# A change to a kernel

A Trainium2 kernel in Tile for eight cores. Each change is traced through the code before it is run; then its result is given, and at the end why.

## The inputs

From the reference program:

~~~python
D_MODEL = 1024
BATCH = 1
SEQ = 512
DEPTH = 1
CONV_DIM = 512
CONV_WIDTH = 31
GLA_HEADS = 4
GLA_DK = 128
GLA_DV = 256
GLA_LOWRANK = 16
GLA_TAU = 16.0
GLA_CHUNK = 64
QK_DIM = GLA_HEADS * GLA_DK
V_DIM = GLA_HEADS * GLA_DV
N_BRANCH = 2
N_GROUPS = 4
EXPERTS_PER_GROUP = 8
N_EXPERTS = N_GROUPS * EXPERTS_PER_GROUP
TOP_K = 2
D_EXPERT = 512
EPS = 1e-6
N_MOD = 6
IN_SIZES = (2 * CONV_DIM, QK_DIM, QK_DIM, V_DIM, V_DIM, GLA_LOWRANK, N_BRANCH * D_MODEL)
IN_DIM = 2 * CONV_DIM + 2 * QK_DIM + 2 * V_DIM + GLA_LOWRANK + N_BRANCH * D_MODEL
kernel_name = "hybrid_conv_gla_hmoe_adaln_block"
_drawn_inputs = setup_float32
def setup_float32(seed: int = 0) -> dict:
    key = jax.random.key(0)
    ks = jax.random.split(key, 32)
    f32 = jnp.float32
    L, D = DEPTH, D_MODEL
    def nrm(k, shape, scale):
        return jax.random.normal(k, shape, f32) * scale
    def gain(k, shape):
        return 1.0 + 0.05 * jax.random.normal(k, shape, f32)
    return {
        "x": jax.random.normal(ks[0], (BATCH, SEQ, D), f32),
        "c": jax.random.normal(ks[1], (BATCH, D), f32),
        "w_ada": nrm(ks[2], (L, D, N_MOD * D), 0.5 * D ** -0.5),
        "b_ada": nrm(ks[3], (L, N_MOD * D), 0.02),
        "g_norm1": gain(ks[4], (L, D)),
        "w_in": nrm(ks[5], (L, D, IN_DIM), D ** -0.5),
        "w_dw": nrm(ks[6], (L, CONV_WIDTH, 1, CONV_DIM), CONV_WIDTH ** -0.5),
        "b_dw": nrm(ks[7], (L, CONV_DIM), 0.02),
        "g_conv_ln": gain(ks[8], (L, CONV_DIM)),
        "b_conv_ln": nrm(ks[9], (L, CONV_DIM), 0.02),
        "w_conv_pw": nrm(ks[10], (L, CONV_DIM, D), CONV_DIM ** -0.5),
        "b_conv_pw": nrm(ks[11], (L, D), 0.02),
        "w_a2": nrm(ks[12], (L, GLA_LOWRANK, QK_DIM), GLA_LOWRANK ** -0.5),
        "b_a2": nrm(ks[13], (L, QK_DIM), 0.02),
        "g_gla_norm": gain(ks[14], (L, V_DIM)),
        "w_gla_o": nrm(ks[15], (L, V_DIM, D), V_DIM ** -0.5),
        "w_out": nrm(ks[16], (L, D, D), D ** -0.5),
        "g_norm2": gain(ks[17], (L, D)),
        "w_router_g": nrm(ks[18], (L, D, N_GROUPS), D ** -0.5),
        "b_router_g": nrm(ks[19], (L, N_GROUPS), 0.01),
        "w_router_e": nrm(ks[20], (L, D, N_EXPERTS), D ** -0.5),
        "b_router_e": nrm(ks[21], (L, N_EXPERTS), 0.01),
        "w1": nrm(ks[22], (L, N_EXPERTS, D, D_EXPERT), D ** -0.5),
        "w3": nrm(ks[23], (L, N_EXPERTS, D, D_EXPERT), D ** -0.5),
        "w2": nrm(ks[24], (L, N_EXPERTS, D_EXPERT, D), D_EXPERT ** -0.5),
        "w_ada_f": nrm(ks[25], (D, 2 * D), 0.5 * D ** -0.5),
        "b_ada_f": nrm(ks[26], (2 * D,), 0.02),
        "g_final": gain(ks[27], (D,)),
    }
def setup_float32(seed=0):
    import zlib
    import numpy as np
    out = dict(_drawn_inputs(seed))
    spreads = {}
    factors = {'b_ada': 3.148,
     'g_norm1': 4.174,
     'b_dw': 8.0,
     'g_conv_ln': 6.823,
     'b_conv_ln': 23.778,
     'b_conv_pw': 23.677,
     'b_a2': 8.0,
     'g_gla_norm': 7.477,
     'g_norm2': 3.353,
     'b_router_g': 8.0,
     'b_router_e': 31.064}
    for name, (base, spread) in spreads.items():
        noise = np.random.default_rng([zlib.crc32(name.encode()), seed]).standard_normal(out[name].shape)
        drawn = base * np.exp(spread * noise) if base else spread * noise
        out[name] = __import__('jax').numpy.asarray(drawn.astype(out[name].dtype))
    for name, factor in factors.items():
        out[name] = (out[name] * factor).astype(out[name].dtype)
    return out
def setup_inputs():
    return {k: jnp.asarray(v).astype(jnp.bfloat16) for k, v in setup_float32(0).items()}
~~~

## The kernel

This version passes the check below. Parts that the changes do not touch are left out, as marked.

~~~python
import numpy as np
import concourse.bass as bass
import concourse.tile as tile
from concourse import mybir
F32, F16, BF = mybir.dt.float32, mybir.dt.float16, mybir.dt.bfloat16
AF = mybir.ActivationFunctionType
OP = mybir.AluOpType
G8 = [list(range(8))]
ALL = ("core_a", "core_b", "hbm")
D, S, CAP = 1024, 512, 64
EPS = 1e-6
def input_shard_spec():
# ... lines 13 to 30 left out
def _pack(cols, dt):
    off, parts, o = {}, [], 0
    for k, v in cols.items():
        off[k] = (o, v.shape[1])
        o += v.shape[1]
        parts.append(v)
    return np.concatenate(parts, 1).astype(dt), off
def _consts():
    i = np.arange(128)
    r, c = i[:, None], i[None, :]
    sel = np.zeros((128, 4))
    sel[np.arange(32), np.arange(32) % 4] = 1
    selv = np.zeros((128, 12))
    for p in range(96):
        j, g = p % 12 // 3, p % 3
        selv[p, 4 * g + j] = 1
    sst = np.zeros((128, 2))
    sst[np.arange(16), np.arange(16) % 2] = 1
    a = {
        "ident": np.eye(128),
        "triu": (r <= c) * (-1 / 16.0),
        "rev": (r > c) * (-1 / 16.0),
# ... lines 53 to 59 stand in the diff
        "pos": np.tile((np.arange(64)[:, None] < np.arange(64)[None, :]) * 1.0, (2, 2)),
        "iota": np.tile(np.arange(1, CAP + 1)[None, :], (128, 1)),
# ... lines 62 to 70 stand in the diff
    def __init__(self, eng, tc):
        self._e, self._tc = eng, tc
    def __getattr__(self, n):
        f = getattr(self._e, n)
        def g(*a, **k):
            r = f(*a, **k)
            if hasattr(r, "ins"):
                self._tc.keep_in_program_order(r)
            return r
        return g
def kernel(tc: tile.TileContext, ins: dict, outs: list) -> None:
    nc = tc.nc
    V, A, T, P, SP = (Pin(e, tc) for e in (nc.vector, nc.scalar, nc.tensor, nc.gpsimd, nc.sync))
    out = outs[0]
    (cA_, oA), (cB_, oB) = _consts()
    cAd = nc.inline_tensor(cA_, name="cAd")
    cBd = nc.inline_tensor(cB_, name="cBd")
    pid = nc.sync.partition_id()
    head = pid // 2
    oth = head * 4 + 1 - pid
    with (
        tc.sbuf_pool(name="sb", bufs=1) as sb,
        tc.psum_pool(name="ps", bufs=1) as pp,
        nc.allow_non_contiguous_dma(reason="small vectors and column slices"),
        nc.allow_low_precision(reason="fp16 operands"),
    ):
# ... lines 97 to 103 stand in the diff
        def ld(out_, in_, window=4):
            r_ = SP.dma_start(out=out_, in_=in_)
            if window and len(loads) >= window:
                tc.add_manual_dep(r_.ins, loads[-window].ins.name, mybir.DependencyInfo(mybir.DependencyClass.Sync, mybir.DependencyReason.DATA), reason="paced")
            loads.append(r_)
            return r_
        modr = t([32, 512], F32, "modr")
        modr2 = t([96, 512], F32, "modr2")
        lnr = t([16, 512], F16, "lnr")
        oga = t([128, 8, 512], F16, "oga")
        ogr = oga[:]
        yr = [oga[:, 4 * i:4 * i + 4].rearrange("p a (b f) -> p (a b) f", b=2).bitcast(BF) for i in range(2)]
        zall = t([128, 8, 512], F16, "zall")
        u2r = zall[:]
        fr = [zall[:, 4 * i:4 * i + 4].rearrange("p a (b f) -> p (a b) f", b=2).bitcast(BF) for i in range(2)]
        mTr = t([128, 8, 64], F16, "mTr")
        cbr = t([128, 8, 4], F32, "cbr")
        shared = [modr, modr2, lnr, oga, zall, mTr, cbr]
        cA = t(list(cA_.shape), F16, "cA")
        cB = t(list(cB_.shape), F32, "cB")
        kA = {k: cA[:, o:o + n] for k, (o, n) in oA.items()}
        kB = {k: cB[:, o:o + n] for k, (o, n) in oB.items()}
        ident, ones = kA["ident"], kA["ones"]
        x_sb = t([128, 4, 1024], BF, "x_sb", tag="w1_2")
        csb = t([128, 1], BF, "csb")
        wa1 = t([128, 2048], BF, "wa1", tag="w3_3")
        b16 = t([20, 512], BF, "b16")
# ... lines 131 to 147 stand in the diff
        wqk = t([128, 8, 256], BF, "wqk", tag="w2_1")
        wv = t([128, 8, 256], BF, "wv", tag="w3_1")
# ... lines 150 to 170 stand in the diff
        def gather(dst, src, pat):
            s = next(sems)
            inc = cc.remote_dma_broadcast_einops(dst, src, remote_sem=s, repeat=pat)
            cc.wait_inc(s, inc, acquire=[dst])
        def a2a(dst, src, pat):
# ... lines 176 to 189 stand in the diff
        V.tensor_scalar(out=ch[:], in0=csb[:], scalar1=0.5, scalar2=None, op0=OP.mult)
        ca = t([128, 1], F32, "ca")
        V.scalar_tensor_tensor(out=ca[:], in0=th[:], scalar=1.0, in1=ch[:], op0=OP.add, op1=OP.mult)
        ca32 = t([128, 32], F16, "ca32")
        V.tensor_copy(out=ca32[:], in_=ca[:].to_broadcast([128, 32]))
        ARS = AF.Abs_reciprocal_sqrt
        def mod_partial(wt, dst):
            pm = ps([128, 512], name="pm")
# ... lines 198 to 231 stand in the diff
            T.matmul(pmod[:, i, :], lhsT=b16[0:4, 128 * i:128 * i + 128], rhs=ident[0:4, 0:4], start=False, stop=True)
        A1 = t([128, 8], F32, "A1")
        sh1 = t([128, 8], F32, "sh1")
        pv = pmod.rearrange("p i j -> p j i")
# ... lines 236 to 247 stand in the diff
        wgo = t([128, 8, 128], BF, "wgo")
        xo = t([128, 512], BF, "xo")
        wr = t([128, 8, 36], BF, "wr")
        brr = t([1, 36], BF, "brr")
        wa2x = t([128, 4096], BF, "wa2x", tag="w2_3")
        waf = t([128, 2048], BF, "waf", tag="w3_2")
        wo = [t([128, 4, 1024], BF, f"wo{i}", tag=["w2_2", "w3_3"][i]) for i in range(2)]
        w1t = [t([128, 8, 512], BF, f"w1_{e}") for e in range(2)]
        w3t = [t([128, 8, 512], BF, "w3_0"), None]
        w2t = [None] * 4
        def ld1(tile_, w, e):
            src = ins[w][0, e].rearrange("(k p) f -> p k f", p=128)
            n = src.shape[1] // 4
            for j in range(4):
                ld(tile_[:, n * j:n * j + n], src[:, n * j:n * j + n])
        for j in range(4):
            ld(wa2x[:, 1024 * j:1024 * j + 1024], ins["w_ada"][0, :, 2048 + 1024 * j:3072 + 1024 * j])
        for j in range(2):
            ld(waf[:, 1024 * j:1024 * j + 1024], ins["w_ada_f"][:, 1024 * j:1024 * j + 1024])
        ld(b16[12:16, :], ins["b_ada_f"].rearrange("(k f) -> k f", f=512))
        ld(b16[16:18, :], ins["g_norm2"].rearrange("o (k f) -> (o k) f", f=512))
        ld(b16[18:20, :], ins["g_final"].rearrange("(k f) -> k f", f=512))
        ld(wpw[:], ins["w_conv_pw"][0].rearrange("(r p) f -> p r f", p=64))
        ld(wgo[:], ins["w_gla_o"][0].rearrange("(r p) f -> p r f", p=128))
        for i in range(2):
            for j in range(2):
                ld(wo[i][:, 2 * j:2 * j + 2], ins["w_out"][0, 512 * i + 256 * j:512 * i + 256 * j + 256, :].rearrange("(k p) f -> p k f", p=128))
        for hf in range(2):
            ld(xo[64 * hf:64 * hf + 64, :], ins["x"][0, bass.ds(pid * 64, 64), 512 * hf:512 * hf + 512])
        ld(wr[:, :, 0:4], ins["w_router_g"][0].rearrange("(k p) f -> p k f", p=128))
        ld(wr[:, :, 4:36], ins["w_router_e"][0].rearrange("(k p) f -> p k f", p=128))
        ld(brr[:, 0:4], ins["b_router_g"][:, :])
        ld(brr[:, 4:36], ins["b_router_e"][:, :])
# ... lines 281 to 283 left out
        w3t[1] = t([128, 8, 512], BF, "w3_1b", tag="w3_1")
        ld1(w3t[1], "w3", 1)
        w2t[0] = t([128, 4, 1024], BF, "w2_0b", tag="w2_0")
        ld1(w2t[0], "w2", 0)
        w2t[1] = t([128, 4, 1024], BF, "w2_1b", tag="w2_1")
        ld1(w2t[1], "w2", 1)
        w1t.append(t([128, 8, 512], BF, "w1_2b", tag="w1_2"))
        ld1(w1t[2], "w1", 2)
        w3t.append(t([128, 8, 512], BF, "w3_2b", tag="w3_2"))
        ld1(w3t[2], "w3", 2)
        w1t.append(t([128, 8, 512], BF, "w1_3b", tag="w1_3"))
        ld1(w1t[3], "w1", 3)
        w3t.append(t([128, 8, 512], BF, "w3_3b", tag="w3_3"))
        ld1(w3t[3], "w3", 3)
        w2t[2] = t([128, 4, 1024], BF, "w2_2b", tag="w2_2")
# ... lines 299 to 309 stand in the diff
                T.matmul(pa[32 * j:32 * j + 32, :], lhsT=wa1p[:, 2 * j + kk, :], rhs=uT[:, 2 * j + kk], start=(kk == 0), stop=(kk == 1), tile_position=(0, 32 * j))
# ... lines 311 to 323 stand in the diff
            T.matmul(pb[:, i], lhsT=ls[:, i], rhs=kA["triu"], start=True, stop=True)
        prv = ps([128, 3, 128], name="prv")
        for i in range(3):
            T.matmul(prv[:, i], lhsT=kA["rev"], rhs=ls[:, i], start=True, stop=True)
        bc = tmp("bc")[:].rearrange("p (c i) -> p c i", c=4)
        e1 = tmp("e1")[:].rearrange("p (c i) -> p c i", c=4)
        e2 = tmp("e2")[:].rearrange("p (c i) -> p c i", c=4)
        qe = t([128, 4, 128], F32, "qe")
        ke = t([128, 4, 128], F32, "ke")
        pq3, pk3 = pq.rearrange("p (c i) -> p c i", c=4), pk.rearrange("p (c i) -> p c i", c=4)
        em = t([128, 2, 4], F32, "em")
        bsm = t([128, 4, 1], F32, "bsm")
        V.tensor_copy(out=bsm[:], in_=pb[:, :, 63:64])
# ... lines 337 to 385 stand in the diff
        A.activation(out=Ts[0], in_=pu[:, 0], func=AF.Copy, scale=emm[:, 1:2])
        u0 = tmp("u0")[:, 0:256]
        V.tensor_copy(out=u0, in_=pu[:, 0])
        V.scalar_tensor_tensor(out=Ss[:, 0], in0=u0, scalar=eml[:, 1:2], in1=pu[:, 1], op0=OP.mult, op1=OP.add)
# ... lines 390 to 400 stand in the diff
            for i in range(4):
# ... lines 402 to 444 stand in the diff
        A.copy(out=mu[:], in_=plm[:])
# ... lines 446 to 452 stand in the diff
        zn = tmp("zn", 64, F16)
        V.tensor_tensor(out=zn[:], in0=zc[:], in1=mu[:], op=OP.subtract)
        V.tensor_tensor(out=zn[:], in0=zn[:], in1=rl[:], op=OP.mult)
# ... lines 456 to 517 stand in the diff
        def rms_rows(src, name):
            sq = t([128, 1], F32, "sq" + name)
            A.activation(out=junk2[:, 0:512], in_=src, func=AF.Square, accum_out=sq[:])
# ... lines 521 to 527 stand in the diff
        rs2 = rms_rows(h[:], "2")
        table(AF.Exp)
        V.tensor_tensor(out=hs[:], in0=h[:], in1=vecs["sc2"][:], op=OP.mult)
        V.scalar_tensor_tensor(out=u2[:], in0=hs[:], scalar=rs2[:], in1=vecs["sh2"][:], op0=OP.mult, op1=OP.add)
        gather(u2r, u2[:], "R p f -> S p R f")
        put = ps([128, 4, 128], F16, name="put")
        for j in range(4):
            T.transpose(put[:, j], u2[:, 128 * j:128 * j + 128], ident)
        u2T = t([128, 4, 128], F16, "u2T")
        V.tensor_copy(out=u2T[:], in_=put[:])
        pl_ = ps([128, 36], name="plg")
        for k in range(8):
            for half in range(2):
                T.matmul(pl_[64 * half:64 * half + 64, :], lhsT=u2T[:, k % 4, 64 * (k // 4):64 * (k // 4) + 64], rhs=wr[:, k, :], start=(k == 0), stop=False, tile_position=(0, 64 * half))
        for half in range(2):
            T.matmul(pl_[64 * half:64 * half + 64, :], lhsT=ones[0:1, 0:64], rhs=brr[:], start=False, stop=True, tile_position=(0, 64 * half))
        lg = t([128, 36], F32, "lg")
        V.tensor_copy(out=lg[:], in_=pl_[:])
        gm = t([128, 8], F32, "gm")
        V.tensor_reduce(out=gm[:, 0:1], in_=lg[:, 0:4], axis=mybir.AxisListType.X, op=OP.max)
        V.tensor_scalar(out=gm[:, 1:2], in0=gm[:, 0:1], scalar1=-1.0, scalar2=None, op0=OP.mult)
        eg = t([128, 4], F32, "eg")
        A.activation(out=eg[:], in_=lg[:, 0:4], func=AF.Exp, bias=gm[:, 1:2], accum_out=gm[:, 2:3])
        bigm = t([128, 4], F32, "bigm")
        V.tensor_scalar(out=bigm[:], in0=lg[:, 0:4], scalar1=gm[:, 0:1], scalar2=-1e30, op0=OP.is_lt, op1=OP.mult)
        lem = t([128, 4, 8], F32, "lem")
        V.tensor_tensor(out=lem[:], in0=lg[:, 4:36].rearrange("p (g e) -> p g e", g=4), in1=bigm[:].unsqueeze(2).to_broadcast([128, 4, 8]), op=OP.add)
        lemf = lem[:].rearrange("p g e -> p (g e)")
        mx = t([128, 8], F32, "mx")
        V.max(out=mx[:], in_=lemf)
        nv = t([128, 1], F32, "nv")
        V.tensor_scalar(out=nv[:], in0=mx[:, 0:1], scalar1=-1.0, scalar2=None, op0=OP.mult)
        ee = t([128, 32], F32, "ee")
        A.activation(out=ee[:], in_=lemf, func=AF.Exp, bias=nv[:])
        e2_ = t([128, 1], F32, "e2_")
        A.activation(out=e2_[:], in_=mx[:, 1:2], func=AF.Exp, bias=nv[:])
        den = t([128, 2], F32, "den")
        V.scalar_tensor_tensor(out=den[:, 0:1], in0=e2_[:], scalar=1.0, in1=gm[:, 2:3], op0=OP.add, op1=OP.mult)
        V.reciprocal(out=den[:, 1:2], in_=den[:, 0:1])
        V.tensor_scalar(out=ee[:], in0=ee[:], scalar1=den[:, 1:2], scalar2=None, op0=OP.mult)
# ... lines 568 to 573 stand in the diff
        ppos = ps([128, 32], name="ppos")
        T.matmul(ppos[:], lhsT=kA["pos"][0:64, :], rhs=mk[0:64, :], start=True, stop=False)
        for r in range(1, 8):
            T.matmul(ppos[:, 4 * r:32], lhsT=ones[0:64, :], rhs=mk[0:64, 0:32 - 4 * r], start=False, stop=(r == 7))
        posm = t([128, 32], F16, "posm")
        V.scalar_tensor_tensor(out=posm[:], in0=ppos[:], scalar=1.0, in1=mk[:], op0=OP.add, op1=OP.mult)
        Pm = t([128, CAP, 32], F16, "Pm", tag="uT")
        V.tensor_tensor(out=Pm[:], in0=iotaM[:], in1=posm[:].unsqueeze(1).to_broadcast([128, CAP, 32]), op=OP.is_equal)
        c16r = t([128, 32], F16, "c16r")
        V.tensor_copy(out=c16r[:], in_=cbf)
        Pr = Pm[:].rearrange("p s (r e) -> p r e s", r=8)
        xg = t([128, 8, 256], F16, "xg", tag="wcr")
        for q in range(4):
            px = [ps([128, 256], name=f"px{hf}") for hf in range(2)]
            for r in range(8):
                for hf in range(2):
                    T.matmul(px[hf][:], lhsT=u2r[64 * hf:64 * hf + 64, r, 128 * q:128 * q + 128], rhs=Pr[64 * hf:64 * hf + 64, r], start=(r == 0), stop=(r == 7), tile_position=(64 * hf, 0))
            V.tensor_copy(out=xg[:, q], in_=px[0][:])
            A.copy(out=xg[:, 4 + q], in_=px[1][:])
        hid = t([128, 4, 4, 64], F16, "hid", tag="v")
        ye = t([128, 2, 1024], BF, "ye")
        wsl = t([128, 2], F32, "wsl")
        PT = t([128, 2, 8, 64], F16, "PT", tag="dg")
        def up(e):
            ph = ps([128, 2, 4, 64], name="ph")
# ... lines 599 to 607 left out
        def down(q):
            for hf in range(2):
                pe_ = ps([128, 512], name="pye")
                for f in range(4):
                    for j in range(2):
                        e = 2 * q + j
                        T.matmul(pe_[64 * j:64 * j + 64, :], lhsT=hid[:, e, f], rhs=w2t[e][:, f, 512 * hf:512 * hf + 512], start=(f == 0), stop=(f == 3), tile_position=(0, 64 * j))
                A.activation(out=ye[:, q, 512 * hf:512 * hf + 512], in_=pe_[:], func=AF.Copy, scale=wsl[:, q:q + 1])
        up(0)
        ppt = ps([128, 2, 8, 64], F16, name="ppt")
        for q in range(2):
            for r in range(8):
                for j in range(2):
                    T.transpose(ppt[64 * j:64 * j + 64, q, r], Pr[0:64, r, 2 * q + j], ident[0:64, 0:64], tile_position=(0, 64 * j))
        A.copy(out=PT[:], in_=ppt[:])
        pws = ps([128, 2], name="pws")
        for q in range(2):
            for r in range(8):
                for j in range(2):
                    e = 2 * q + j
                    T.matmul(pws[64 * j:64 * j + 64, q:q + 1], lhsT=Pr[0:64, r, e], rhs=c16r[0:64, 4 * r + e:4 * r + e + 1], start=(r == 0), stop=(r == 7), tile_position=(0, 64 * j))
        V.tensor_copy(out=wsl[:], in_=pws[:])
        up(1)
        up(2)
# ... lines 632 to 638 stand in the diff
            yp = ypt[:, c2]
            for s2 in range(4):
                py_ = ps([128, 2, 256], name="pys")
                for s in range(2):
                    for q in range(2):
                        for hf in range(2):
                            c0 = 512 * hf + 256 * c2
                            T.matmul(py_[64 * hf:64 * hf + 64, s], lhsT=PT[:, q, 2 * s2 + s], rhs=ye[:, q, c0:c0 + 256], start=(q == 0), stop=(q == 1), tile_position=(0, 64 * hf))
                if s2 % 2 == 0:
                    V.tensor_copy(out=yp[:, 2 * s2:2 * s2 + 2], in_=py_[:])
# ... lines 649 to 654 stand in the diff
            pyt = ps([128, 256], name="pyt")
            for r in range(8):
                T.matmul(pyt[:], lhsT=idb[:], rhs=yr[c2][:, r], start=(r == 0), stop=(r == 7))
            V.tensor_tensor(out=h2[:, cs], in0=pyt[:], in1=vecs["ga2"][:, cs], op=OP.mult)
            V.tensor_tensor(out=h2[:, cs], in0=h2[:, cs], in1=h[:, cs], op=OP.add)
            A.activation(out=junk2[:, cs], in_=h2[:, cs], func=AF.Square, accum_out=sqf[:, c2:c2 + 1])
        prf = ps([128, 1], name="prf")
# ... lines 662 to 668 stand in the diff
            fin = t([128, 256], BF, "fin", bufs=2)
            V.scalar_tensor_tensor(out=fin[:], in0=h2[:, cs], scalar=rsf[:], in1=vecs["shf"][:, cs], op0=OP.mult, op1=OP.add)
            gather(fr[c2], fin[:], "R p f -> S p R f")
            for hf in range(2):
                eng = (SP, A)[hf]
                eng.dma_start(out=out[0].rearrange("(r p) f -> p r f", p=64)[:, :, 512 * hf + 256 * c2:512 * hf + 256 * c2 + 256], in_=fr[c2][64 * hf:64 * hf + 64])
        cc_cm.__exit__(None, None, None)
~~~

## The check

Each version is built for the chip and then run in the instruction-level simulator with its race detector on. The run must end, and the outputs must be finite and agree with the reference within bounds. A version can fail by a data race, a semaphore race, a deadlock, NaN or inf, wrong values, a read of memory that it has not written, or a refusal by the build. The simulator fills memory that was never written with NaN and refuses most reads of bytes that still belong to an earlier tile. Tile gives a tile its slot at its first write; tiles of one tag take their slots in the order in which the code first writes them, while other ready work may be reordered; a deadlock over slots is found when the kernel is built.

## Change 1, to the kernel above

~~~diff
--- before.py
+++ after.py
@@ -53,7 +53,6 @@
         "mask": (r <= c) * 1.0,
         "ones": np.ones((128, 128)),
         "mean": np.full((128, 32), 1.0 / 512),
-        "sel": sel,
         "selv": selv,
         "sst": sst,
         "dident": (r % 64 == np.arange(64)[None, :]) * 1.0,
@@ -62,9 +61,8 @@
     }
     b = {
         "pair": (r % 64 == c % 64) * 1.0,
+        "e16": (r == 16) * 1.0,
         "sel": sel,
-        "e16": (r == 16) * 1.0,
-        "eps": np.full((128, 1), EPS),
     }
     return _pack(a, np.float16), _pack(b, np.float32)
 class Pin:
@@ -97,7 +95,7 @@
         def t(shape, dt, name, tag=None, bufs=1):
             return sb.tile(shape, dt, name=name, tag=tag or name, bufs=bufs)
         def tmp(name, p=128, dt=F32):
-            return sb.tile([p, 512], dt, name=name, tag="tmp", bufs=5)
+            return sb.tile([p, 512], dt, name=name, tag="tmp", bufs=8)
         def ps(shape, dt=F32, name="p"):
             return pp.tile(shape, dt, name=name, tag="ps", bufs=8)
         loads = []
@@ -131,17 +129,17 @@
         vt = t([32, 128], BF, "vt")
         wa1p = t([128, 8, 32], BF, "wa1p")
         wa2f = t([128, 128], BF, "wa2f")
+        eps = t([128, 1], F32, "eps")
+        dm = t([1, 1], F32, "dm")
+        def table(func):
+            A.activation(out=dm[:], in_=eps[0:1], func=func)
+        V.memset(eps[:], EPS)
         V.memset(vt[:], 0.0)
         V.memset(wa1p[:], 0.0)
         V.memset(wa2f[:], 0.0)
         zp = t([128, 544], F16, "zp")
         V.memset(zp[:, 0:32], 0.0)
-        A.dma_start(out=csb[:], in_=ins["c"].rearrange("o (p f) -> (o p) f", p=128))
-        A.dma_start(out=wa1[:], in_=ins["w_ada"][0, :, 0:2048])
-        A.dma_start(out=cA[:], in_=cAd[:])
-        A.dma_start(out=cB[:], in_=cBd[:])
-        for i in range(4):
-            ld(x_sb[:, i], ins["x"][0, 128 * i:128 * i + 128, :], 0)
+        table(AF.Tanh)
         w_in = ins["w_in"]
         def win(c0, n):
             return w_in[0, :, bass.ds(c0, n)].rearrange("(k p) f -> p k f", p=128)
@@ -150,21 +148,31 @@
         wcr = t([128, 2, 8, 128], BF, "wcr")
         wcg, wr_ = wcr[:, 0], wcr[:, 1]
         wgt = t([128, 8, 256], BF, "wgt", tag="w1_3")
-        ld(wa1p[:, :, 0:16], win(4096, 16), 0)
-        ld(wqk[:, :, 0:128], win(head * 128 + 1024, 128), 0)
+        ld(cA[:], cAd[:], 0)
+        ld(csb[:], ins["c"].rearrange("o (p f) -> (o p) f", p=128), 0)
+        for i in range(2):
+            ld(x_sb[:, i], ins["x"][0, 128 * i:128 * i + 128, :], 0)
+        ld(wa1[:], ins["w_ada"][0, :, 0:2048], 0)
+        for i in range(2, 4):
+            ld(x_sb[:, i], ins["x"][0, 128 * i:128 * i + 128, :], 0)
         ld(vt[0:8, :], ins["g_norm1"].rearrange("o (k p) -> (o k) p", p=128), 0)
         ld(b16[0:12, :], ins["b_ada"].rearrange("o (k f) -> (o k) f", f=512), 0)
-        for j in range(4):
-            P.dma_start(out=wa2f[32 * j:32 * j + 16, :], in_=ins["w_a2"][0])
-        P.dma_start(out=wa2f[16:17, :], in_=ins["b_a2"][:, :])
+        ld(wqk[:, :, 0:128], win(head * 128 + 1024, 128), 0)
+        ld(wa1p[:, :, 0:16], win(4096, 16), 0)
+        ld(cB[:], cBd[:], 0)
+        ld(wcg[:, :, 0:64], win(pid * 64, 64))
+        ld(wcg[:, :, 64:128], win(pid * 64 + 512, 64))
+        ld(wqk[:, :, 128:256], win(head * 128 + 1536, 128))
+        ld(wr_, win(pid * 128 + 3072, 128))
+        ld(wv[:, :, 0:128], win(pid * 128 + 2048, 128))
+        ld(wv[:, :, 128:256], win(oth * 128 + 2048, 128))
         P.dma_start(out=vt[8:9, :], in_=ins["g_gla_norm"][:, :])
         P.dma_start(out=vt[9:10, :], in_=ins["b_conv_pw"][:, :])
-        ld(wqk[:, :, 128:256], win(head * 128 + 1536, 128))
-        ld(wcg[:, :, 0:64], win(pid * 64, 64))
-        ld(wcg[:, :, 64:128], win(pid * 64 + 512, 64))
-        ld(wv[:, :, 0:128], win(pid * 128 + 2048, 128))
-        ld(wv[:, :, 128:256], win(oth * 128 + 2048, 128))
-        ld(wr_, win(pid * 128 + 3072, 128))
+        P.dma_start(out=vt[10:11, 0:64], in_=ins["b_dw"][:, :])
+        P.dma_start(out=vt[11:12, 0:64], in_=ins["g_conv_ln"][:, :])
+        P.dma_start(out=vt[12:13, 0:64], in_=ins["b_conv_ln"][:, :])
+        P.dma_start(out=vt[16:32, 0:64], in_=ins["w_dw"][0, 0:31:2, 0, :])
+        P.dma_start(out=vt[17:32, 64:128], in_=ins["w_dw"][0, 1:31:2, 0, :])
         cc_cm = tc.collective(replica_groups=G8, shared_outs=[x_[:] for x_ in shared], sems=14)
         cc = cc_cm.__enter__()
         sems = iter(cc.sems)
@@ -176,14 +184,11 @@
             s = next(sems)
             inc = cc.remote_dma_broadcast_einops(dst, src, remote_sem=s, rearrange=pat)
             cc.wait_inc(s, inc, acquire=[dst])
-        P.dma_start(out=vt[10:11, 0:64], in_=ins["b_dw"][:, :])
-        P.dma_start(out=vt[11:12, 0:64], in_=ins["g_conv_ln"][:, :])
-        P.dma_start(out=vt[12:13, 0:64], in_=ins["b_conv_ln"][:, :])
-        P.dma_start(out=vt[16:32, 0:64], in_=ins["w_dw"][0, 0:31:2, 0, :])
-        P.dma_start(out=vt[17:32, 64:128], in_=ins["w_dw"][0, 1:31:2, 0, :])
-        dm = t([1, 8], F32, "dm")
-        def table(func):
-            A.activation(out=dm[0:1, 0:1], in_=kB["eps"][0:1, :], func=func)
+        wz = ps([128, 512], name="wz")
+        def warm(n):
+            for _ in range(n):
+                T.matmul(wz[:], lhsT=ident, rhs=cA[:, 0:512], start=True, stop=True)
+        warm(6)
         th = t([128, 1], F32, "cth")
         A.activation(out=th[:], in_=csb[:], func=AF.Tanh, scale=0.5)
         ch = t([128, 1], F32, "chalf")
@@ -198,34 +203,37 @@
             for j in range(4):
                 T.matmul(pm[32 * j:32 * j + 32, :], lhsT=ca32[:], rhs=wt[:, 512 * j:512 * j + 512], start=True, stop=True, tile_position=(0, 32 * j))
             A.copy(out=dst, in_=pm[:])
-        xn = t([128, 4, 1024], F16, "xn", tag="w1_0")
+        xn = t([128, 4, 1024], F16, "xn", tag="w2_0")
         ssx = t([128, 4], F32, "ssx")
         rsx = t([128, 4], F32, "rsx")
         junk = t([128, 1024], F16, "junk")
         junk2 = t([128, 1024], F16, "junk2")
         sq_a = lambda i: A.activation(out=junk[:], in_=x_sb[:, i], func=AF.Square, accum_out=ssx[:, i:i + 1])
         sq_v = lambda i: V.scalar_tensor_tensor(out=junk2[:], in0=x_sb[:, i], scalar=1.0, in1=x_sb[:, i], op0=OP.mult, op1=OP.mult, accum_out=ssx[:, i:i + 1])
-        nrm = lambda a, b: A.activation(out=rsx[:, a:b], in_=ssx[:, a:b], func=ARS, scale=1.0 / D, bias=kB["eps"])
+        nrm = lambda a, b: A.activation(out=rsx[:, a:b], in_=ssx[:, a:b], func=ARS, scale=1.0 / D, bias=eps[:])
         sq_a(0)
         sq_v(1)
         msrc = tmp("msrc")
         mod_partial(wa1, msrc[:])
         gather(modr[:], msrc[0:128:32, :], "R p f -> S (R p) f")
-        nrm(0, 2)
+        for j in range(4):
+            P.dma_start(out=wa2f[32 * j:32 * j + 16, :], in_=ins["w_a2"][0])
+        P.dma_start(out=wa2f[16:17, :], in_=ins["b_a2"][:, :])
         sq_a(2)
         sq_v(3)
-        nrm(2, 4)
+        table(ARS)
+        nrm(0, 4)
         for i in range(4):
             V.tensor_scalar(out=xn[:, i], in0=x_sb[:, i], scalar1=rsx[:, i:i + 1], scalar2=None, op0=OP.mult)
+        xT = [ps([128, 2, 512], F16, name=f"pt{kk}") for kk in range(4)]
+        for i in range(4):
+            for k in range(8):
+                T.transpose(xT[k // 2][:, k % 2, 128 * i:128 * i + 128], xn[:, i, 128 * k:128 * k + 128], ident)
         pvt = ps([128, 32], name="pvt")
         T.matmul(pvt[:], lhsT=vt[:], rhs=ident[0:32, 0:32], start=True, stop=True)
         vT = t([128, 32], F32, "vT")
         V.tensor_copy(out=vT[:], in_=pvt[:])
         g1s, ggl, bpw, bdw, lng, lnb = vT[:, 0:8], vT[:, 8:9], vT[:, 9:10], vT[0:64, 10:11], vT[0:64, 11:12], vT[0:64, 12:13]
-        xT = [ps([128, 2, 512], F16, name=f"pt{kk}") for kk in range(4)]
-        for i in range(4):
-            for k in range(8):
-                T.transpose(xT[k // 2][:, k % 2, 128 * i:128 * i + 128], xn[:, i, 128 * k:128 * k + 128], ident)
         pmod = ps([128, 4, 4], name="pmod")
         for i in range(4):
             T.matmul(pmod[:, i, :], lhsT=modr[:, 128 * i:128 * i + 128], rhs=kB["sel"][0:32, :], start=True, stop=False)
@@ -236,12 +244,13 @@
         V.scalar_tensor_tensor(out=A1[:].rearrange("p (j i) -> p j i", j=2), in0=pv[:, 2:4, :], scalar=1.0, in1=g1s.rearrange("p (j i) -> p j i", j=2), op0=OP.add, op1=OP.mult)
         V.tensor_copy(out=sh1[:].rearrange("p (j i) -> p j i", j=2), in_=pv[:, 0:2, :])
         uT = t([128, 8, 512], F16, "uT")
-        for k in range(8):
+        for k in (0, 4, 1, 2, 5, 3, 6, 7):
             src = xT[k // 2][:, k % 2, :]
-            if k in (1, 4, 6):
+            if k in (4, 5, 6):
                 A.activation(out=uT[:, k], in_=src, func=AF.Identity, scale=A1[:, k:k + 1], bias=sh1[:, k:k + 1])
             else:
                 V.tensor_scalar(out=uT[:, k], in0=src, scalar1=A1[:, k:k + 1], scalar2=sh1[:, k:k + 1], op0=OP.mult, op1=OP.add)
+        msr = t([128, 3, 512], F32, "msr", tag="w2_0")
         ld(wgt[:, :, 0:128], win(pid * 128 + 4112, 128))
         ld(wgt[:, :, 128:256], win(pid * 128 + 5136, 128))
         wpw = t([64, 8, 128], BF, "wpw")
@@ -299,11 +308,13 @@
         ld1(w2t[2], "w2", 2)
         w2t[3] = t([128, 4, 1024], BF, "w2_3b", tag="w2_3")
         ld1(w2t[3], "w2", 3)
-        def projT(w, c0, name):
+        def projT(w, c0, name, order=range(8)):
             p_ = ps([128, 512], name=name)
-            for k in range(8):
-                T.matmul(p_[:], lhsT=w[:, k, c0:c0 + 128], rhs=uT[:, k], start=(k == 0), stop=(k == 7))
+            order = list(order)
+            for n_, k in enumerate(order):
+                T.matmul(p_[:], lhsT=w[:, k, c0:c0 + 128], rhs=uT[:, k], start=(n_ == 0), stop=(n_ == 7))
             return p_
+        pq = projT(wqk, 0, "pq", (0, 4, 1, 2, 5, 3, 6, 7))
         pa = ps([128, 512], name="pa1")
         for kk in range(2):
             for j in range(4):
@@ -311,13 +322,19 @@
         a1 = t([128, 512], F16, "a1")
         A.activation(out=a1[:], in_=pa[:], func=AF.Identity, bias=kB["e16"])
         table(AF.Softplus)
-        pq = projT(wqk, 0, "pq")
+        pc = projT(wcg, 0, "pc")
         pg = ps([128, 4, 128], name="pg")
         for i in range(4):
             T.matmul(pg[:, i], lhsT=a1[:, 128 * i:128 * i + 128], rhs=wa2f[:], start=True, stop=True)
         ls = t([128, 4, 128], F16, "ls")
         A.activation(out=ls[:], in_=pg[:], func=AF.Softplus, scale=-1.0)
         table(AF.Exp)
+        sg = tmp("sg", 64)
+        A.activation(out=sg[:], in_=pc[64:128, :], func=AF.Tanh, scale=0.5)
+        V.scalar_tensor_tensor(out=zp[0:64, 30:542], in0=sg[:], scalar=1.0, in1=pc[0:64, :], op0=OP.add, op1=OP.mult)
+        dg = t([128, 16, 64], F16, "dg")
+        P.tensor_tensor(out=dg[:], in0=kA["dident"].unsqueeze(1).to_broadcast([128, 16, 64]), in1=vT[:, 16:32].unsqueeze(2).to_broadcast([128, 16, 64]), op=OP.mult)
+        P.tensor_copy(out=zp[64:128, 31:543], in_=zp[0:64, 30:542])
         pk = projT(wqk, 128, "pk")
         pb = ps([128, 4, 128], name="pb")
         for i in range(4):
@@ -337,49 +354,68 @@
         for c2 in (slice(0, 2), slice(2, 4)):
             V.tensor_tensor(out=bc[:, c2], in0=pb[:, c2], in1=bsm[:, c2].to_broadcast([128, 2, 128]), op=OP.subtract)
             V.tensor_scalar(out=bc[:, c2], in0=bc[:, c2], scalar1=40.0, scalar2=-40.0, op0=OP.min, op1=OP.max)
-        A.activation(out=em[:, 0].unsqueeze(2), in_=bsm[:], func=AF.Exp)
-        A.activation(out=em[:, 1].unsqueeze(2), in_=pb[:, :, 127:128], func=AF.Exp)
         el = tmp("el")[:, 0:384].rearrange("p (c i) -> p c i", c=3)
         A.activation(out=el, in_=prv[:], func=AF.Exp)
         for c2 in (slice(0, 2), slice(2, 4)):
             A.activation(out=e1[:, c2], in_=bc[:, c2], func=AF.Exp)
             A.activation(out=e2[:, c2], in_=bc[:, c2], func=AF.Exp, scale=-1.0)
+        A.activation(out=em[:, 0].unsqueeze(2), in_=bsm[:], func=AF.Exp)
+        A.activation(out=em[:, 1].unsqueeze(2), in_=pb[:, :, 127:128], func=AF.Exp)
         pkt = ps([128, 3, 128], name="pkt")
         for i in range(3):
             for k in range(8):
                 T.matmul(pkt[:, i], lhsT=uT[:, k, 128 * i:128 * i + 128], rhs=wqk[:, k, 128:256], start=(k == 0), stop=(k == 7))
         klt = t([128, 3, 128], F16, "klt")
-        V.tensor_tensor(out=klt[:], in0=pkt[:], in1=el, op=OP.mult)
         for c2 in (slice(0, 2), slice(2, 4)):
             V.scalar_tensor_tensor(out=qe[:, c2], in0=pq3[:, c2], scalar=128 ** -0.5, in1=e1[:, c2], op0=OP.mult, op1=OP.mult)
             V.tensor_tensor(out=ke[:, c2], in0=pk3[:, c2], in1=e2[:, c2], op=OP.mult)
-        pc = projT(wcg, 0, "pc")
-        sg = tmp("sg", 64)
-        A.activation(out=sg[:], in_=pc[64:128, :], func=AF.Tanh, scale=0.5)
+        V.tensor_tensor(out=klt[:], in0=pkt[:], in1=el, op=OP.mult)
+        pz = ps([64, 512], name="pz")
+        for m in range(16):
+            T.matmul(pz[:], lhsT=dg[:, m, :], rhs=zp[:, 2 * m:2 * m + 512], start=(m == 0), stop=(m == 15))
+        zc = t([64, 512], F16, "zc")
+        A.activation(out=zc[:], in_=pz[:], func=AF.Identity, scale=0.5, bias=bdw)
+        zq = t([64, 512], BF, "zq")
+        A.activation(out=zq[:], in_=zc[:], func=AF.Square)
+        pat = ps([128, 4, 128], name="pat")
+        for i in range(4):
+            T.matmul(pat[:, i], lhsT=ke[:, i], rhs=qe[:, i], start=True, stop=True)
+        aT = t([128, 4, 128], F16, "aT")
+        pr = projT(wr_, 0, "pr")
+        pl = ps([64, 512], name="pl")
+        T.matmul(pl[0:32, :], lhsT=kA["mean"][0:64, :], rhs=zc[:], start=True, stop=True, tile_position=(0, 0))
+        T.matmul(pl[32:64, :], lhsT=kA["mean"][0:64, :], rhs=zq[:], start=True, stop=True, tile_position=(0, 32))
+        V.tensor_tensor(out=aT[:], in0=pat[:], in1=kA["mask"].unsqueeze(1).to_broadcast([128, 4, 128]), op=OP.mult)
+        ths = tmp("ths")
+        A.activation(out=ths[:], in_=pr[:], func=AF.Tanh, scale=0.5)
+        table(ARS)
+        lns = t([64, 512], F16, "lns")
+        V.tensor_copy(out=lns[:], in_=pl[:])
+        gather(lnr[:], lns[0:64:32, :], "R p f -> S (R p) f")
+        idb = t([128, 128], BF, "idb")
+        P.tensor_copy(out=idb[:], in_=ident)
+        iotaM = t([128, CAP, 32], F16, "iotaM")
+        P.tensor_copy(out=iotaM[:], in_=kA["iota"].unsqueeze(2).to_broadcast([128, CAP, 32]))
+        sr = tmp("sr")
+        V.scalar_tensor_tensor(out=sr[:], in0=ths[:], scalar=1.0, in1=pr[:], op0=OP.add, op1=OP.mult)
         v = t([128, 4, 256], F16, "v")
         for i2 in range(2):
             pvv = ps([128, 2, 256], name="pvv")
             for i in range(2):
                 for k in range(8):
                     T.matmul(pvv[:, i], lhsT=uT[:, k, 256 * i2 + 128 * i:256 * i2 + 128 * i + 128], rhs=wv[:, k, :], start=(k == 0), stop=(k == 7))
-            A.copy(out=v[:, 2 * i2:2 * i2 + 2], in_=pvv[:])
-        V.scalar_tensor_tensor(out=zp[0:64, 30:542], in0=sg[:], scalar=1.0, in1=pc[0:64, :], op0=OP.add, op1=OP.mult)
-        P.tensor_copy(out=zp[64:128, 31:543], in_=zp[0:64, 30:542])
-        dg = t([128, 16, 64], F16, "dg")
-        P.tensor_tensor(out=dg[:], in0=kA["dident"].unsqueeze(1).to_broadcast([128, 16, 64]), in1=vT[:, 16:32].unsqueeze(2).to_broadcast([128, 16, 64]), op=OP.mult)
-        idb = t([128, 128], BF, "idb")
-        P.tensor_copy(out=idb[:], in_=ident)
-        iotaM = t([128, CAP, 32], F16, "iotaM")
-        P.tensor_copy(out=iotaM[:], in_=kA["iota"].unsqueeze(2).to_broadcast([128, CAP, 32]))
-        pat = ps([128, 4, 128], name="pat")
-        for i in range(4):
-            T.matmul(pat[:, i], lhsT=ke[:, i], rhs=qe[:, i], start=True, stop=True)
-        aT = t([128, 4, 128], F16, "aT")
-        V.tensor_tensor(out=aT[:], in0=pat[:], in1=kA["mask"].unsqueeze(1).to_broadcast([128, 4, 128]), op=OP.mult)
+            if i2 == 0:
+                A.copy(out=v[:, 0:2], in_=pvv[:])
+            else:
+                V.tensor_copy(out=v[:, 2:4], in_=pvv[:])
         pu = ps([128, 2, 256], name="pu")
         pu2 = ps([128, 256], name="pu2")
         for i in range(3):
             T.matmul(pu[:, i] if i < 2 else pu2[:], lhsT=klt[:, i], rhs=v[:, i], start=True, stop=True)
+        plm = ps([64, 512], name="plm")
+        plv = ps([64, 512], name="plv")
+        T.matmul(plm[:], lhsT=kA["sst"][0:16, 0:1].to_broadcast([16, 64]), rhs=lnr[:], start=True, stop=True)
+        T.matmul(plv[:], lhsT=kA["sst"][0:16, 1:2].to_broadcast([16, 64]), rhs=lnr[:], start=True, stop=True)
         Ss = tmp("Ss")[:].rearrange("p (c i) -> p c i", c=2)
         Ts = [tmp(f"Ts{i}")[:, 0:256] for i in range(3)]
         emm, eml = em[:, 0, :], em[:, 1, :]
@@ -390,11 +426,6 @@
         A.activation(out=Ts[1], in_=Ss[:, 0], func=AF.Copy, scale=emm[:, 2:3])
         V.scalar_tensor_tensor(out=Ss[:, 1], in0=Ss[:, 0], scalar=eml[:, 2:3], in1=pu2[:], op0=OP.mult, op1=OP.add)
         A.activation(out=Ts[2], in_=Ss[:, 1], func=AF.Copy, scale=emm[:, 3:4])
-        pr = projT(wr_, 0, "pr")
-        ths = tmp("ths")
-        A.activation(out=ths[:], in_=pr[:], func=AF.Tanh, scale=0.5)
-        sr = tmp("sr")
-        V.scalar_tensor_tensor(out=sr[:], in0=ths[:], scalar=1.0, in1=pr[:], op0=OP.add, op1=OP.mult)
         po = [ps([128, 4, 128], name=f"po{h_}") for h_ in range(2)]
         for h_ in range(2):
             hs_ = slice(128 * h_, 128 * h_ + 128)
@@ -402,43 +433,6 @@
                 T.matmul(po[h_][:, i], lhsT=v[:, i, hs_], rhs=aT[:, i], start=True, stop=(i == 0))
                 if i > 0:
                     T.matmul(po[h_][:, i], lhsT=Ts[i - 1][:, hs_], rhs=qe[:, i], start=False, stop=True)
-        gh = t([128, 1], F32, "gh")
-        V.tensor_scalar(out=gh[:], in0=ggl, scalar1=0.5, scalar2=None, op0=OP.mult)
-        ogf = tmp("ogf")
-        V.tensor_tensor(out=ogf[:], in0=po[0].rearrange("p c i -> p (c i)"), in1=sr[:], op=OP.mult)
-        o2 = t([128, 2, 512], BF, "o2", tag="junk")
-        for h_ in range(2):
-            A.activation(out=o2[:, h_], in_=po[h_].rearrange("p c i -> p (c i)"), func=AF.Square)
-        table(ARS)
-        pss = ps([128, 512], name="pss")
-        pz = ps([64, 512], name="pz")
-        for m in range(16):
-            T.matmul(pz[:], lhsT=dg[:, m, :], rhs=zp[:, 2 * m:2 * m + 512], start=(m == 0), stop=(m == 15))
-        for h_ in range(2):
-            T.matmul(pss[:], lhsT=ones, rhs=o2[:, h_], start=(h_ == 0), stop=(h_ == 1))
-        rsb = tmp("rsb")
-        A.activation(out=rsb[:], in_=pss[:], func=ARS, scale=1.0 / 256, bias=kB["eps"])
-        og = t([128, 512], F16, "og")
-        V.scalar_tensor_tensor(out=og[:], in0=ogf[:], scalar=gh[:], in1=rsb[:], op0=OP.mult, op1=OP.mult)
-        gather(ogr, og[:], "R p f -> S p R f")
-        zc = t([64, 512], F16, "zc")
-        A.activation(out=zc[:], in_=pz[:], func=AF.Identity, scale=0.5, bias=bdw)
-        zq = t([64, 512], BF, "zq")
-        A.activation(out=zq[:], in_=zc[:], func=AF.Square)
-        pl = ps([64, 512], name="pl")
-        T.matmul(pl[0:32, :], lhsT=kA["mean"][0:64, :], rhs=zc[:], start=True, stop=True, tile_position=(0, 0))
-        T.matmul(pl[32:64, :], lhsT=kA["mean"][0:64, :], rhs=zq[:], start=True, stop=True, tile_position=(0, 32))
-        lns = t([64, 512], F16, "lns")
-        V.tensor_copy(out=lns[:], in_=pl[:])
-        gather(lnr[:], lns[0:64:32, :], "R p f -> S (R p) f")
-        gts = []
-        for b in range(2):
-            pgt = projT(wgt, 128 * b, "pgt")
-            gts.append(pgt)
-        plm = ps([64, 512], name="plm")
-        plv = ps([64, 512], name="plv")
-        T.matmul(plm[:], lhsT=kA["sst"][0:16, 0:1].to_broadcast([16, 64]), rhs=lnr[:], start=True, stop=True)
-        T.matmul(plv[:], lhsT=kA["sst"][0:16, 1:2].to_broadcast([16, 64]), rhs=lnr[:], start=True, stop=True)
         mu = tmp("mu", 64, F16)
         mq = tmp("mq", 64)
         rl = tmp("rl", 64, F16)
@@ -446,7 +440,7 @@
         A.activation(out=mq[:], in_=plm[:], func=AF.Square)
         V.tensor_tensor(out=mq[:], in0=plv[:], in1=mq[:], op=OP.subtract)
         V.tensor_scalar(out=mq[:], in0=mq[:], scalar1=0.0, scalar2=None, op0=OP.max)
-        A.activation(out=rl[:], in_=mq[:], func=ARS, bias=kB["eps"][0:64])
+        A.activation(out=rl[:], in_=mq[:], func=ARS, bias=eps[0:64])
         table(AF.Tanh)
         lgh = t([64, 2], F32, "lgh")
         V.tensor_scalar(out=lgh[:], in0=vT[0:64, 11:13], scalar1=0.5, scalar2=None, op0=OP.mult)
@@ -456,62 +450,82 @@
         V.tensor_scalar(out=zn[:], in0=zn[:], scalar1=lgh[:, 0:1], scalar2=lgh[:, 1:2], op0=OP.mult, op1=OP.add)
         tz = tmp("tz", 64, F16)
         A.activation(out=tz[:], in_=zn[:], func=AF.Tanh)
+        table(ARS)
         zz = t([64, 512], F16, "zz")
         V.scalar_tensor_tensor(out=zz[:], in0=tz[:], scalar=1.0, in1=zn[:], op0=OP.add, op1=OP.mult)
         gather(zall[0:64], zz[:], "R p f -> S p R f")
+        gh = t([128, 1], F32, "gh")
+        V.tensor_scalar(out=gh[:], in0=ggl, scalar1=0.5, scalar2=None, op0=OP.mult)
+        ogf = tmp("ogf")
+        V.tensor_tensor(out=ogf[:], in0=po[0].rearrange("p c i -> p (c i)"), in1=sr[:], op=OP.mult)
+        o2 = t([128, 2, 512], BF, "o2", tag="junk")
+        for h_ in range(2):
+            A.activation(out=o2[:, h_], in_=po[h_].rearrange("p c i -> p (c i)"), func=AF.Square)
+        pss = ps([128, 512], name="pss")
+        for h_ in range(2):
+            T.matmul(pss[:], lhsT=ones, rhs=o2[:, h_], start=(h_ == 0), stop=(h_ == 1))
+        rsb = tmp("rsb")
+        A.activation(out=rsb[:], in_=pss[:], func=ARS, scale=1.0 / 256, bias=eps[:])
+        table(AF.Tanh)
+        og = t([128, 512], F16, "og")
+        V.scalar_tensor_tensor(out=og[:], in0=ogf[:], scalar=gh[:], in1=rsb[:], op0=OP.mult, op1=OP.mult)
+        gather(ogr, og[:], "R p f -> S p R f")
+        for g in range(3):
+            mod_partial(wa2x[:, 2048 * g:2048 * g + 2048] if g < 2 else waf, msr[:, g])
+        gather(modr2[:], msr[0:128:32], "R p g f -> S (R p g) f")
         gt = []
         for b in range(2):
+            pgt = projT(wgt, 128 * b, "pgt")
             tg = tmp(f"tg{b}")
-            A.activation(out=tg[:], in_=gts[b][:], func=AF.Tanh, scale=0.5)
+            A.activation(out=tg[:], in_=pgt[:], func=AF.Tanh, scale=0.5)
             g_ = t([128, 512], F16, f"gt{b}")
             V.tensor_scalar(out=g_[:], in0=tg[:], scalar1=0.5, scalar2=0.5, op0=OP.mult, op1=OP.add)
             gt.append(g_)
-        msr = t([128, 3, 512], F32, "msr", tag="msr")
-        for g in range(3):
-            mod_partial(wa2x[:, 2048 * g:2048 * g + 2048] if g < 2 else waf, msr[:, g])
-        gather(modr2[:], msr[0:128:32], "R p g f -> S (R p g) f")
-        pyg = ps([128, 512], name="pyg")
-        for r in range(8):
-            T.matmul(pyg[:], lhsT=wgo[:, r, :], rhs=ogr[:, r], start=(r == 0), stop=(r == 7))
-        mm2 = tmp("mm2")
-        V.tensor_tensor(out=mm2[:], in0=pyg[:], in1=gt[1][:], op=OP.mult)
         pyc = ps([128, 512], name="pyc")
         for r in range(8):
             T.matmul(pyc[:], lhsT=wpw[:, r, :], rhs=zall[0:64, r], start=(r == 0), stop=(r == 7))
         mm1 = tmp("mm1")
         V.scalar_tensor_tensor(out=mm1[:], in0=pyc[:], scalar=bpw, in1=gt[0][:], op0=OP.add, op1=OP.mult)
+        mm2 = tmp("mm2")
         mT = t([128, 512], F16, "mT", tag="zq")
-        V.tensor_tensor(out=mT[:], in0=mm1[:], in1=mm2[:], op=OP.add)
+        for c2 in (slice(0, 256), slice(256, 512)):
+            pyg = ps([128, 256], name="pyg")
+            for r in range(8):
+                T.matmul(pyg[:], lhsT=wgo[:, r, :], rhs=ogr[:, r, c2], start=(r == 0), stop=(r == 7))
+            V.tensor_tensor(out=mm2[:, c2], in0=pyg[:], in1=gt[1][:, c2], op=OP.mult)
+            V.tensor_tensor(out=mT[:, c2], in0=mm1[:, c2], in1=mm2[:, c2], op=OP.add)
         a2a(mTr[:], mT[:].rearrange("p (s f) -> p s f", s=8), "R p S f -> S p R f")
-        vecs = {}
         mhi = t([96, 512], F16, "mhi", tag="a1")
         mlo = t([96, 512], F16, "mlo", tag="ls")
         V.tensor_copy(out=mhi[:], in_=modr2[:])
         V.tensor_tensor(out=mlo[:], in0=modr2[:], in1=mhi[:], op=OP.subtract)
-        for vi, n in enumerate(["ga1", "sh2", "sc2", "ga2", "shf", "scf"]):
+        vecs = {}
+        vnames = ["ga1", "sh2", "sc2", "ga2", "shf", "scf"]
+        def mod_vec(n, gain=False):
+            vi = vnames.index(n)
             pm = ps([128, 512], name="pvec")
-            for hf in range(2):
-                q = 2 * vi + hf
-                T.matmul(pm[64 * hf:64 * hf + 64, :], lhsT=kA["selv"][0:96, q:q + 1].to_broadcast([96, 64]), rhs=mhi[:], start=True, stop=False, tile_position=(0, 64 * hf))
-            for hf in range(2):
-                q = 2 * vi + hf
-                T.matmul(pm[64 * hf:64 * hf + 64, :], lhsT=kA["selv"][0:96, q:q + 1].to_broadcast([96, 64]), rhs=mlo[:], start=False, stop=False, tile_position=(0, 64 * hf))
-            for hf in range(2):
-                q = 2 * vi + hf
-                T.matmul(pm[64 * hf:64 * hf + 64, :], lhsT=ident[0:20, 4 + q:5 + q].to_broadcast([20, 64]), rhs=b16[:], start=False, stop=True, tile_position=(0, 64 * hf))
+            def rows(dst, lhs, rhs, start, stop):
+                for hf in range(2):
+                    T.matmul(dst[64 * hf:64 * hf + 64, :], lhsT=lhs(hf), rhs=rhs, start=start, stop=stop, tile_position=(0, 64 * hf))
+            sv = lambda hf: kA["selv"][0:96, 2 * vi + hf:2 * vi + hf + 1].to_broadcast([96, 64])
+            rows(pm, sv, mhi[:], True, False)
+            rows(pm, sv, mlo[:], False, False)
+            rows(pm, lambda hf: ident[0:20, 4 + 2 * vi + hf:5 + 2 * vi + hf].to_broadcast([20, 64]), b16[:], False, True)
             vecs[n] = t([128, 512], F32, "v_" + n)
             A.copy(out=vecs[n][:], in_=pm[:])
-        for gi, n in enumerate(["sc2", "scf"]):
-            pm = ps([128, 512], name="pgn")
-            for hf in range(2):
-                q = 16 + 2 * gi + hf
-                T.matmul(pm[64 * hf:64 * hf + 64, :], lhsT=ident[0:20, q:q + 1].to_broadcast([20, 64]), rhs=b16[:], start=True, stop=True, tile_position=(0, 64 * hf))
-            V.scalar_tensor_tensor(out=vecs[n][:], in0=vecs[n][:], scalar=1.0, in1=pm[:], op0=OP.add, op1=OP.mult)
-        table(ARS)
+            if gain:
+                q = 16 if n == "sc2" else 18
+                pg_ = ps([128, 512], name="pgn")
+                rows(pg_, lambda hf: ident[0:20, q + hf:q + hf + 1].to_broadcast([20, 64]), b16[:], True, True)
+                V.scalar_tensor_tensor(out=vecs[n][:], in0=vecs[n][:], scalar=1.0, in1=pg_[:], op0=OP.add, op1=OP.mult)
+        mod_vec("ga1")
         py = ps([128, 512], name="py")
         for k in range(8):
             for hf in range(2):
                 T.matmul(py[64 * hf:64 * hf + 64, :], lhsT=mTr[:, k], rhs=wo[k // 4][:, k % 4, 512 * hf:512 * hf + 512], start=(k == 0), stop=(k == 7), tile_position=(0, 64 * hf))
+        mod_vec("sc2", True)
+        mod_vec("sh2")
+        table(ARS)
         h = t([128, 512], F32, "h")
         V.tensor_tensor(out=h[:], in0=py[:], in1=vecs["ga1"][:], op=OP.mult)
         V.tensor_tensor(out=h[:], in0=h[:], in1=xo[:], op=OP.add)
@@ -521,7 +535,7 @@
             pr_ = ps([128, 1], name="prr")
             T.matmul(pr_[:], lhsT=kB["pair"], rhs=sq[:], start=True, stop=True)
             rs = t([128, 1], F32, "rs" + name)
-            A.activation(out=rs[:], in_=pr_[:], func=ARS, scale=1.0 / D, bias=kB["eps"])
+            A.activation(out=rs[:], in_=pr_[:], func=ARS, scale=1.0 / D, bias=eps[:])
             return rs
         hs = t([128, 512], F32, "hs", tag="qe")
         u2 = t([128, 512], F16, "u2")
@@ -568,6 +582,10 @@
         comb = t([128, 32], F32, "comb")
         V.scalar_tensor_tensor(out=comb[:], in0=lemf, scalar=mx[:, 1:2], in1=ee[:], op0=OP.is_ge, op1=OP.mult)
         a2a(cbr[:], comb[:].rearrange("p (s e) -> p s e", s=8), "R p S e -> S p R e")
+        for n in ("ga2", "shf"):
+            mod_vec(n)
+        mod_vec("scf", True)
+        warm(4)
         cbf = cbr[:].rearrange("p r e -> p (r e)")
         mk = t([128, 32], F16, "mk")
         V.tensor_scalar(out=mk[:], in0=cbf, scalar1=0.0, scalar2=None, op0=OP.is_gt)
@@ -632,7 +650,6 @@
         down(0)
         up(3)
         down(1)
-        table(ARS)
         h2 = t([128, 512], F32, "h2", tag="ke")
         ypt = t([128, 2, 8, 256], BF, "ypt", tag="w1_0")
         for c2 in range(2):
@@ -649,6 +666,7 @@
                 else:
                     A.copy(out=yp[:, 2 * s2:2 * s2 + 2], in_=py_[:])
             a2a(yr[c2], yp, "R p S f -> S p R f")
+        table(ARS)
         sqf = t([128, 2], F32, "sqf")
         for c2 in range(2):
             cs = slice(256 * c2, 256 * c2 + 256)
@@ -662,7 +680,7 @@
         for c2 in range(2):
             T.matmul(prf[:], lhsT=kB["pair"], rhs=sqf[:, c2:c2 + 1], start=(c2 == 0), stop=(c2 == 1))
         rsf = t([128, 1], F32, "rsf")
-        A.activation(out=rsf[:], in_=prf[:], func=ARS, scale=1.0 / D, bias=kB["eps"])
+        A.activation(out=rsf[:], in_=prf[:], func=ARS, scale=1.0 / D, bias=eps[:])
         V.tensor_tensor(out=h2[:], in0=h2[:], in1=vecs["scf"][:], op=OP.mult)
         for c2 in range(2):
             cs = slice(256 * c2, 256 * c2 + 256)
~~~

### Trace

1. Hunks in order.
- Constants: fp16 `sel` and fp32 `eps` leave the packed arrays; `e16` and `sel` swap places.
- `tmp`: `bufs=5` becomes `bufs=8`, tag `tmp`.
- Setup: a new tile `eps` [128,1], and `dm` moves up and becomes [1,1]; `table` now reads `eps[0:1]`.
- Loads: `cA`, `cB`, `csb`, `wa1` move from the A queue to SP through `ld`; the `wa2f` DMAs move below the first gather, and the `vt` DMAs move above the collective.
- `wz`: one tile of PSUM tag `ps`, written by `warm(6)` and later by `warm(4)`.
- `xn`: tag `w1_0` becomes `w2_0`. The transposes move before `pvt`.
- `uT`: new k order and engine split. `msr` is declared here with tag `w2_0`.
- `projT`: gains `order`. The conv, LN, `pr` and `v` blocks move earlier, and the `ogr` gather and `wgt` projections move later.
- `pyg`: split into two 256-column halves.
- Mod vectors: a function `mod_vec`, called in two groups.
- `table(ARS)` moves after the expert a2a; every `kB["eps"]` becomes `eps`.

2. Constants. Does any printed line still read `kA["sel"]` or `kB["eps"]`? The `pmod` matmul reads `kB["sel"][0:32, :]`, which stays in `b`. Each printed `kB["eps"]` has become `eps`, sliced `[0:64]` for `rl` and `[0:1]` for `table`. Offsets come from `_pack`, so the order of `e16` and `sel` is free. `V.memset(eps[:], EPS)` stands before `table(AF.Tanh)`, so the bytes are written before the first read.

3. Warm-up. Is `cA[:, 0:512]` in bounds? `ident`, `triu`, `rev` and `mask` alone make 4 × 128 = 512 columns. `wz` is [128,512] fp32, 2048 bytes, exactly one bank by the Trainium skill's PSUM page. Nothing reads `wz`, and each matmul has `start=True`.

4. PSUM slots, with `wz` holding one of 8 until `warm(4)`. Early: `wz`, `pm`, four `xT`, `pvt`, `pmod` make 8. `pq` needs a ninth, and `pm` is freed by `A.copy(out=dst, in_=pm[:])`, whose data come from `ca32` and `wa1`. Middle: `wz`, `pq`, `pk`, `pb`, `prv`, `pkt` make 6, plus `pz` and `pat`, 8; `pr` needs another, and `pb` and `prv` are freed by the `bc`, `em` and `el` lines, which need nothing from `pr`. Later: `wz`, `pu`, `pu2`, `plm`, `plv`, `po0`, `po1` make 7. The PSUM pool closes no cycle in these places.

5. Conv move. `zp[0:64]` is written by V, then `P.tensor_copy(out=zp[64:128, 31:543], ...)` reads it, and `pz` reads both; Tile orders these by their accesses. GpSimd touches only SBUF here (`dg`, `zp`, `idb`, `iotaM`), which respects the rule that it has no PSUM port. `vT` is read by `dg` after `V.tensor_copy(out=vT[:], in_=pvt[:])`. `pq` is accumulated in order (0,4,1,2,5,3,6,7) with `start` on `n_ == 0` and `stop` on `n_ == 7`, so each k is taken once.

6. `tmp` with 8 buffers costs 3 × 2048 = 6144 bytes more per partition, while `msr` loses its own slot of 3 × 512 × 4 = 6144 bytes. The growth is close to nothing, so no space sum is needed.

7. Tag `w2_0`, which has one buffer. Its printed tiles are `xn` [128,4,1024] F16, `msr`, and `w2t[0] = t([128, 4, 1024], BF, "w2_0b", tag="w2_0")`. Which is first written when?
- `xn` by `V.tensor_scalar(out=xn[:, i], ...)`, four writes; last read by the transposes at i=3, k=7.
- `w2_0b` by `ld1(w2t[0], "w2", 0)`, in the load block before `projT` is defined.
- `msr` by `mod_partial(..., msr[:, g])`, whose `A.copy(out=dst, in_=pm[:])` stands after `gather(ogr, ...)`.

The declaration of `msr` precedes the load, but the slot is given at the first write. The code's first-write order is therefore `xn`, `w2_0b`, `msr`. Lines 281 to 283 are left out and cannot be judged; no printed line writes `msr` earlier.

8. Does `xn` to `w2_0b` close? The four SP loads of `w2_0b` wait for the last transpose of `xn`, which needs `x_sb` and `rsx` only. Those loads are earlier on SP, so this pair makes progress.

9. Does `w2_0b` to `msr` close? The slot is freed after the last read of `w2t[0]`. That read is in `down(0)`: q=0, j=0 gives e=0, `rhs=w2t[e][:, f, 512 * hf:512 * hf + 512]`, for f=0 to 3 and hf=0 and 1. The copy for g=0 into `msr[:, 0]` must wait for the eighth of these matmuls.

10. Can `down(0)` run without `msr`? It reads `hid`, which comes from the expert `up` calls; the body of `up` is left out. Printed lines still bind it. `xg` is built from `u2r` and `Pr`, and `u2r` is filled by `gather(u2r, u2[:], ...)`. `u2` needs `hs` and `vecs["sc2"]`; the latter is made by `mod_vec` from `mhi` and `mlo`, which are made from `modr2`. `modr2` is filled by `gather(modr2[:], msr[0:128:32], ...)`.

Engine order gives the same cycle without the data path through `up`. `Pin` keeps program order on A and on T. On A, the copy to `msr[:, 0]` precedes the copies of `vecs`. On T, `mod_vec`'s matmuls need `mhi`, and they precede every matmul of `down(0)`. So `msr` waits for `down(0)`, `down(0)` follows `mod_vec`, `mod_vec` needs `modr2`, and `modr2` needs `msr`.

11. Could a reorder save it? If `msr` were written before the loads of `w2_0b`, the loads would wait for its gather and all would go on. First writes of one tag keep the order of the code, so that schedule is not available. In the earlier version `msr` had `tag="msr"`, a slot shared with no printed tile, so the edge did not exist.

12. Remaining places. `xn` leaving `w1_0` only loosens the loads of `w1t[0]`. The `sems` iterator is drawn by modr, lnr, zall, ogr, modr2, mTr, u2r, cbr, two `yr` and two `fr`: 12 of 14. `pyg` halves write disjoint columns of `mm2` and `mT`. `scf` has its gain rows at 18 + hf, where `b16[18:20]` holds `g_final`; `sc2` uses 16 + hf for `g_norm2`. `vecs["ga2"]`, `["shf"]` and `["scf"]` are written before their reads after the expert stage.

13. Weighing. The constants, PSUM, conv and vector changes all closed. The single slot of `w2_0` closes a cycle on every schedule: `w2_0b` takes it before `msr` and gives it up only after work that needs `msr`. A slot deadlock is found when the kernel is built, ahead of any race or value. The forecast is a deadlock at build; the remaining doubt lies in the left-out lines.

Verdict before the run: it deadlocks (chance of passing: 5 in 100).

### Result

The version deadlocked.

~~~text
concourse.bass_interp.DeadlockException: Deadlock detected!
Tile msr_265 (needed by I-641, InstTensorCopy from kernel.py::74) is waiting for a slot of tag 'w2_0' of pool 'sb' (bufs=1); all of that tag's slots are held by w2_0b_318.
Tile pyg_706 (needed by I-707, InstMatmult from kernel.py::74) is waiting for a slot of tag 'ps' of pool 'ps' (bufs=8); all of that tag's slots are held by pgt_656, pgt_669, pm_636, pm_642, pm_648, pyc_682, pyg_695, wz_159.
Tile w3_3b_343 (needed by I-344, InstDMACopy from kernel.py::74) is waiting for a slot of tag 'w3_3' of pool 'sb' (bufs=1); all of that tag's slots are held by wo1_276.
If the tiles on a line above must be live at the same time, raise bufs= for their tag or give some of them another tag.
Core 0, ins I-345, InstDMACopy from kernel.py::74 deadlocked waiting for instruction I-344, InstDMACopy from kernel.py::74 to start in instruction I-345
Core 0, ins I-346, InstDMACopy from kernel.py::74 deadlocked waiting for instruction I-345, InstDMACopy from kernel.py::74 to start in instruction I-346
Core 0, ins I-352, InstDMACopy from kernel.py::74 deadlocked waiting for instruction I-347, InstDMACopy from kernels/tile_own_455054d2e1c
~~~

## Trying a fix

Steps 7, 9 and 10 found it: msr_265, needed by I-641, waits for the one buffer of 'w2_0', held by w2_0b_318. A repair must free that slot before `down(0)`; loading `w2t[0]` after the modr2 gather does so. A separate `msr` slot needs 6144 bytes more, while the printed tiles leave roughly 1 KiB of 208 KiB.

~~~diff
--- before.py
+++ after.py
@@ -293,6 +293,4 @@
         w3t[1] = t([128, 8, 512], BF, "w3_1b", tag="w3_1")
         ld1(w3t[1], "w3", 1)
-        w2t[0] = t([128, 4, 1024], BF, "w2_0b", tag="w2_0")
-        ld1(w2t[0], "w2", 0)
         w2t[1] = t([128, 4, 1024], BF, "w2_1b", tag="w2_1")
         ld1(w2t[1], "w2", 1)
@@ -474,4 +472,6 @@
             mod_partial(wa2x[:, 2048 * g:2048 * g + 2048] if g < 2 else waf, msr[:, g])
         gather(modr2[:], msr[0:128:32], "R p g f -> S (R p g) f")
+        w2t[0] = t([128, 4, 1024], BF, "w2_0b", tag="w2_0")
+        ld1(w2t[0], "w2", 0)
         gt = []
         for b in range(2):
~~~

The first writes become `xn`, `msr`, `w2_0b`, so `msr` waits only for the transposes. The moved loads stand on SP behind `w3_3b` and `w2_2b`, which wait for `py`; `py` needs no `w2t[0]`, and `down(0)` comes later, so no new cycle appears. Space is unchanged, and the `pm` and `pgt` tiles drain once the scalar engine moves. A race or value fault hidden by the deadlock, or something in the left-out lines, remains possible. Chance of passing: 82 in 100.

The patched version passed the check.

The run confirms that `xn`, `msr`, `w2_0b` is a workable order; the patched version was not run on a chip. It does not test the space sum. In the cause, "must free that slot before `down(0)`" is false: the patch lets `msr` take the slot first. The patch cures the fault and keeps the shared tag, but gives up loading `w2t[0]` early: its loads now stand behind those that wait for `py`.

## Why change 1 failed

A tile gets its slot at its first write, and tiles of one tag are first written in the order of the code; both rules come from the check's text. On a tag with one buffer, a tile whose release depends on a second tile's data must therefore not be written ahead of it. Before the change `tag="msr"` gave `msr` a slot that no printed tile shared, so the early weight load held nothing that it needed.

On a chip. The build stops while the instructions are being ordered, so no program exists and nothing reaches a chip.

The trace in hindsight. Steps 7, 9 and 10 decided it and hold, and step 8's conclusion holds too. The counts of 12 semaphores and 6144 bytes recount correctly.

Step 1 is false in saying that the `v` block moves earlier: in the diff `pz`, `pat`, `pr` and `pl` now stand ahead of it, so it comes later. Its "two groups" of `mod_vec` calls are three: `ga1` before `py`, `sc2` and `sh2` after `py`, and the rest after the `cbr` exchange. Step 8 is too narrow in "needs `x_sb` and `rsx` only": the transposes also read `ident`, which an earlier SP load of `cA` fills.

Step 4's count of 7 is right for the place it names; it does not reach the later `pgt`, `pm`, `pyc` and `pyg` tiles, which with `wz_159` hold all 8 slots in the result. That stall hangs on `msr`: the patched version passes with the same PSUM tiles, so step 4's conclusion holds.

Lines 281 to 283 and the body of `up` stayed unseen. Step 10's engine-order path needed neither, and the result settles that no earlier write of `msr` stood there.

To carry over. When a tile is moved onto a shared tag, list that tag's tiles by first write rather than by declaration, and check that, when all its slots are held, one of the tiles holding them can be released without work that depends on the one waiting. Here the tag has one buffer, so that tile is `w2_0b`.
